# A change to a kernel

A Trainium2 kernel in Tile. Each change is traced through the code before it is run; then its result is given, and at the end why.

## The inputs

From the reference program:

~~~python
D_MODEL = 2048
BATCH = 1
SEQ = 256
DEPTH = 2
GRID_W = 64
POOL_WINDOWS = (2, 4, 8, 16)
POOL_GROUPS = 4
POOL_GROUP_W = D_MODEL // 16
POOL_W = POOL_GROUPS * POOL_GROUP_W
ATT_HEAD_DIM = 128
ATT_HEADS = (D_MODEL - POOL_W) // ATT_HEAD_DIM
ATT_KV_HEADS = 4
ATT_GROUP = ATT_HEADS // ATT_KV_HEADS
Q_W = ATT_HEADS * ATT_HEAD_DIM
KV_W = ATT_KV_HEADS * ATT_HEAD_DIM
Q_BLOCK = 128
ROPE_THETA = 10000.0
AB_IN_W = POOL_W + Q_W + 2 * KV_W
AB_OUT_W = POOL_W + Q_W
MLSTM_HEADS = 8
MLSTM_HEAD_DIM = D_MODEL // MLSTM_HEADS
MLSTM_W = MLSTM_HEADS * MLSTM_HEAD_DIM
MLSTM_CHUNK = 64
C_IN_W = 4 * MLSTM_W + 4 * MLSTM_HEADS
FORGET_BIAS = 3.0
D_FF = 5632
CONV_WIDTH = 3
NORM_EPS = 1e-6
kernel_name = "hybrid_pool_gqa_mlstm_convffn_encoder"
_drawn_inputs = setup_inputs
def setup_inputs(seed: int = 0) -> dict:
    key = jax.random.key(seed)
    ks = jax.random.split(key, 20)
    n_even = (DEPTH + 1) // 2
    n_odd = DEPTH // 2
    f32 = jnp.float32
    def dense(k, shape, fan_in):
        return jax.random.normal(k, shape, f32) * (fan_in ** -0.5)
    def gain(k, shape):
        return 1.0 + 0.02 * jax.random.normal(k, shape, f32)
    x = jax.random.normal(ks[0], (BATCH, SEQ, D_MODEL), f32)
    norm_mix = gain(ks[1], (DEPTH, D_MODEL))
    norm_ffn = gain(ks[2], (DEPTH, D_MODEL))
    w_in_ab = dense(ks[3], (n_even, D_MODEL, AB_IN_W), D_MODEL)
    pool_w = dense(ks[4], (n_even, POOL_GROUPS, POOL_GROUP_W, POOL_GROUP_W), POOL_GROUP_W)
    pool_scale = gain(ks[5], (n_even, POOL_W))
    q_norm = gain(ks[6], (n_even, ATT_HEAD_DIM))
    k_norm = gain(ks[7], (n_even, ATT_HEAD_DIM))
    w_out_ab = dense(ks[8], (n_even, AB_OUT_W, D_MODEL), AB_OUT_W)
    w_in_c = dense(ks[9], (n_odd, D_MODEL, C_IN_W), D_MODEL)
    gate_base = jnp.array([0.0, FORGET_BIAS, 0.0, FORGET_BIAS], f32)[None, :, None]
    b_gate_c = (gate_base + 0.1 * jax.random.normal(ks[10], (n_odd, 4, MLSTM_HEADS), f32)).reshape(
        n_odd, 4 * MLSTM_HEADS
    )
    h_norm_c = gain(ks[11], (n_odd, MLSTM_W))
    w_out_c = dense(ks[12], (n_odd, MLSTM_W, D_MODEL), MLSTM_W)
    w_up = dense(ks[13], (DEPTH, D_MODEL, 2 * D_FF), D_MODEL)
    conv_w = dense(ks[14], (DEPTH, CONV_WIDTH, 2 * D_FF), CONV_WIDTH)
    conv_b = 0.02 * jax.random.normal(ks[15], (DEPTH, 2 * D_FF), f32)
    w_down = dense(ks[16], (DEPTH, D_FF, D_MODEL), D_FF)
    return {
        "x": x,
        "norm_mix": norm_mix,
        "norm_ffn": norm_ffn,
        "w_in_ab": w_in_ab,
        "pool_w": pool_w,
        "pool_scale": pool_scale,
        "q_norm": q_norm,
        "k_norm": k_norm,
        "w_out_ab": w_out_ab,
        "w_in_c": w_in_c,
        "b_gate_c": b_gate_c,
        "h_norm_c": h_norm_c,
        "w_out_c": w_out_c,
        "w_up": w_up,
        "conv_w": conv_w,
        "conv_b": conv_b,
        "w_down": w_down,
    }
def setup_inputs(seed=0):
    import zlib
    import numpy as np
    out = dict(_drawn_inputs(seed))
    spreads = {}
    factors = {'pool_scale': 4.151,
     'q_norm': 8.0,
     'k_norm': 8.0,
     'h_norm_c': 23.05,
     'norm_ffn': 3.138,
     'conv_b': 3.208}
    for name, (base, spread) in spreads.items():
        noise = np.random.default_rng([zlib.crc32(name.encode()), seed]).standard_normal(out[name].shape)
        drawn = base * np.exp(spread * noise) if base else spread * noise
        out[name] = jnp.asarray(drawn.astype(out[name].dtype))
    for name, factor in factors.items():
        out[name] = (out[name] * factor).astype(out[name].dtype)
    return out
~~~

## The kernel

This version passes the check below. Parts that the changes do not touch are left out, as marked.

~~~python
from contextlib import ExitStack
import numpy as np
import concourse.bass as bass
import concourse.tile as tile
from concourse import mybir
from concourse._compat import with_exitstack
F32 = mybir.dt.float32
F32R = mybir.dt.float32r
AF = mybir.ActivationFunctionType
ALU = mybir.AluOpType
AX = mybir.AxisListType
PSUM = bass.MemoryType.PSUM
P = 128
D = 2048
S = 256
KT = D // P
# ... lines 17 to 25 left out
MD = 256
DFF = 5632
FT = DFF // P
FCH = [4, 8, 8, 8, 8, 8]
CH = 8
NEG = -1.0e30
NGATE = 96 + 8
WARM = 5
ATT_PARTS = [[4 + h for h in range(8)], [0, 1, 2, 3], [4 + h for h in range(8, 12)]]
ML_PARTS = [list(range(12)), list(range(12, 16))]
NG = 4 * KT
NB = D // 512
C_ID = 0
C_ONE = C_ID + P
C_CONV = C_ONE + P
C_PSC = C_CONV + 2 * 88 * 4
C_HN = C_PSC + 4
NC_ALL = C_HN + 16
A_QN = 0
A_COS = A_QN + 512
A_PW = A_COS + 512
A_INV = A_PW + 512
NC_ATT = A_INV + 1024
M_MSK = 0
M_BG = M_MSK + 512
NC_ML = M_BG + 1
class Stream:
    def __init__(self, nc, wpool, spool, srcs, load_ahead, split_ahead):
        self.nc, self.wpool, self.spool, self.srcs = nc, wpool, spool, srcs
# ... lines 55 to 73 stand in the diff
            then and then(c // n)
        self.hl[i] = hl
        self.n_split += 1
    def ahead(self, i, split=None):
        n = len(self.srcs)
        while self.n_load < min(n, i + self.la + 1):
            if self.n_load >= self.n_split + self.la - self.sa + 1:
                self.split()
            self.load()
        while self.n_split < min(n, i + (self.sa if split is None else split) + 1):
            self.split()
    def next(self):
        i = self.at
        self.ahead(i)
        self.at += 1
        return self.hl.pop(i)
class Weave:
    def __init__(self):
        self.t, self.q = 0.0, []
        self.free = {"pr": 2, "pt": 2, "qt": 2}
    def add(self, gen, delay=0.0):
        self.q.append([self.t + delay, gen])
    def wait(self, ready):
        while not ready():
            yield None
    def take(self, tag):
        yield from self.wait(lambda: self.free[tag])
        self.free[tag] -= 1
    def _run(self, e):
        try:
            d = next(e[1])
# ... lines 105 to 108 left out
        return d is not None
    def tick(self, dt):
        self.t += dt
        for e in list(self.q):
            if e[0] <= self.t and self._run(e):
                break
    def until(self, done):
        while not done():
            ran = False
            for e in sorted(self.q, key=lambda e: e[0]):
                self.t = max(self.t, e[0])
                ran = self._run(e)
                if ran:
                    break
            assert ran, "no task can run"
@with_exitstack
def trunk(ctx: ExitStack, tc: tile.TileContext, gx, xT, xn, call, catt, cml, weights, out):
# ... lines 126 to 131 left out
    actp = pool("act", 1)
# ... lines 133 to 137 left out
    mmp = pool("mm", 2, space=PSUM)
    psp = pool("ps", 4, space=PSUM)
    cst = cp.tile([P, NC_ALL], F32, tag="call", name="cst")
    gcol = cp.tile([P, NG], F32, tag="gcol", name="gcol")
    a_x = actp.tile([P, KT, S], F32, tag="B1", name="xT")
    x = xp.tile([P, 2, D], F32, tag="x", name="x")
    st = Stream(nc, wp, sp, weights, 5, 2)
    gx0 = actp.tile([P, NG + 2 * S], F32, tag="B0", name="gx0")
    ctx.enter_context(tc.manual_schedule(engines={mybir.EngineType.PE}))
    first = ExitStack()
    first.enter_context(tc.manual_schedule(engines={
# ... lines 149 to 151 left out
    st.load(2)
    st.load(2)
    for i in range(2, 8):
        nc.sync.dma_start(a_x[:, 2 * i : 2 * i + 2, :], xT[:, 2 * i - 2 : 2 * i, :])
        st.n_load < 5 and st.load()
    wv = Weave()
    ident = cst[:, C_ID : C_ID + P]
    ones = cst[:, C_ONE : C_ONE + P]
    def gain(n, k):
        c = n * KT + k
        return gcol[:, c : c + 1]
    def mm(out_, lhsT, rhs, start, stop):
        pe.matmul(out_, lhsT, rhs, start=start, stop=stop, skip_group_check=True)
    def rsqrt(ss, n, scale, name):
        t = smp.tile([P, n], F32, tag=f"rv{n}", name=f"rv_{name}")
        v.tensor_scalar(t, ss, scale, EPS, ALU.mult, ALU.add)
# ... lines 168 to 172 left out
        v.tensor_scalar(e, e, -0.5, 1.5, ALU.mult, ALU.add)
# ... lines 174 to 179 left out
    wps = psp.tile([P, 512], F32, tag="ps", name="wps")
    wact = smp.tile([P, 8], F32, tag="qss", name="wact")
    a.activation(wact, mhalf, AF.Copy)
    for i in range(WARM):
        pe.matmul(wps[:, :256], warm[:, :P], warm, start=True, stop=True, skip_group_check=True)
    class Norm:
        def __init__(self, n):
            self.n = n
            self.xx = actp.tile([P, KT, 2, S], F32R, tag="A", name=f"xx{n}")
            self.ss = smp.tile([P, 2, NB], F32, tag="nss", name=f"nss{n}")
            self.blocks, self.R, self.rcol = 0, None, None
        def at(self, k):
            wv.until(lambda: self.blocks > k // 4)
            return self.xx[:, k]
        def add(self, b):
            self.squares(b)
            wv.add(self.block(b), 3.0)
        def block(self, b):
            for k in (4 * b, 4 * b + 2):
                tr = psp.tile([P, 2, S], F32, tag="ps", name=f"xt{self.n}_{k}")
                for j in range(2):
                    for t in range(2):
                        c = (k + j) * P
                        pe.transpose(tr[:, j, t * P : t * P + P], x[:, t, c : c + P], ident)
# ... lines 204 to 221 left out
        def finish(self):
            n = self.n
            yield from wv.wait(lambda: self.blocks == NB)
            s2 = smp.tile([P, 2], F32, tag="nsum", name=f"nsum{n}")
            v.tensor_reduce(s2, self.ss, AX.X, ALU.add)
            self.rcol = rsqrt(s2, 2, 1.0 / D, f"n{n}")
            yield 2.5
            if n % 2 == 0:
                rr = dram.tile([2, P], F32, tag="rr", name=f"rr{n}")
                g.dma_start(rr.rearrange("t p -> p t"), self.rcol)
                R = sm1.tile([P, S], F32, tag="R", name=f"R{n}")
                g.dma_start(R.rearrange("p (t q) -> p t q", t=2), rr.unsqueeze(0).to_broadcast([P, 2, P]))
                self.R = R
                return
            dg = sm1.tile([P, 2, P], F32, tag="dg", name=f"dg{n}")
            for t in range(2):
                v.tensor_scalar_mul(dg[:, t, :], ident, self.rcol[:, t : t + 1])
            yield 1.0
            pr = psp.tile([P, 512], F32, tag="ps", name=f"npr{n}")
            mm(pr[:, 0:S], ones, dg.rearrange("p a b -> p (a b)"), True, True)
            R = sm1.tile([P, S], F32, tag="R", name=f"R{n}")
            v.tensor_copy(R, pr[:, 0:S])
            self.R = R
    def stat_group(act, kts, name):
        ps = mmp.tile([P, 2, 2, S], F32, tag="mm", name=name)
        stat_part(ps, act, kts, True, True)
        return ps
    def stat_part(ps, act, kts, first, last):
        n = len(kts)
        hl = None
        for i, k in enumerate(kts):
            if i % 4 == 0:
                hl = st.next()
            src = act(k)
            c = (i % 4) * 2 * P
            for m in range(2):
                mm(ps[:, m].rearrange("p a b -> p (a b)"), hl[:, 0, c + m * P : c + m * P + P],
                   src.rearrange("p a b -> p (a b)"), first and i == 0, False)
            for m in range(2):
                mm(ps[:, m, 1, :], hl[:, 1, c + m * P : c + m * P + P], src[:, 0, :], False,
                   last and i == n - 1)
            wv.tick(0.645)
    def mov_part(ps, act, kts, first, last):
        n = len(kts)
        hl = None
        for i, k in enumerate(kts):
            if i % 2 == 0:
                hl = st.next()
            src, c = act(k), i % 2 * 512
            wh, wl = hl[:, 0, c : c + 512], hl[:, 1, c : c + 512]
            for t in range(2):
                xh, xl = (src[:, j, t * P : t * P + P] for j in range(2))
                mm(ps[:, t], xh, wh, first and i == 0, False)
                mm(ps[:, t], xh, wl, False, False)
                mm(ps[:, t], xl, wh, False, last and i == n - 1)
            wv.tick(1.29)
    def mov_group(act, name, width=512, before=None, after=None):
        ps = mmp.tile([P, 2, 512 if width > 256 else width], F32, tag="mm", name=name)
        per = CH * P // width
        hl = None
        for k in range(KT):
            if k % per == 0:
                before and before(k)
                hl = st.next()
                after and after(k)
            src = act(k)
# ... lines 288 to 291 left out
            for t, i, j in terms:
                first, last = k == 0 and (width > 256 or t == 0), k == KT - 1 and (width > 256 or t == 1)
# ... lines 294 to 297 left out
    def gather(tp, ps, name):
        tb = tp.tile([P, 2, S], F32, tag="tb", name=f"tb_{name}")
        a.copy(tb, ps[:, :, 1, :])
        v.tensor_add(tb, ps[:, :, 0, :], tb)
        return tb
    def bc(ap, n):
        return ap.unsqueeze(1).to_broadcast([ap.shape[0], n, ap.shape[1]])
    def residual(ps, b, eng=None):
        for t in range(2):
            xs = x[:, t, b * 512 : b * 512 + 512]
            v.tensor_add(xs, xs, ps[:, t])
    def out_proj(cat, norm, name, parts, ready):
        pss = [mmp.tile([P, 2, 512], F32, tag="mm", name=f"op{name}_{i}") for i in range(2)]
        for i, kts in enumerate(parts):
# ... lines 312 to 316 left out
                ps = mmp.tile([P, 2, 512], F32, tag="mm", name=f"op{name}_{b}")
# ... lines 318 to 322 left out
    def attention_layer(norm, nxt):
        with ExitStack() as es:
            def lp(name, bufs):
                return es.enter_context(tc.tile_pool(name=name, bufs=bufs, reuse_waits="tile"))
            kp, tp, t1p = lp("att_c", 1), lp("att_t", 2), lp("att_1", 1)
# ... lines 328 to 331 left out
            def block(ps, ti, dst, name):
# ... lines 333 to 351 left out
                def scales():
                    s3 = ss.rearrange("p (t h) -> p t h", t=2)
# ... lines 354 to 361 left out
                if name == "k":
                    yield from wv.wait(lambda: norm.blocks == NB)
# ... lines 364 to 371 left out
                for h2 in range(2):
                    if name != "k":
                        yield from wv.take("qt")
                    tr = psp.tile([P, 2, S], F32, tag="ps", name=f"tr_{name}{h2}")
# ... lines 376 to 388 left out
            def head(h, qt, hh, kt, vt, rq):
                yield from wv.take("pr")
                kv = h // GROUP
                sc = psp.tile([P, 2, S], F32, tag="ps", name=f"sc{h}")
# ... lines 393 to 415 left out
                tr = psp.tile([P, 2, S], F32, tag="ps", name=f"ptr{h}")
# ... lines 417 to 423 left out
                yield from wv.wait(lambda: "v" in done)
                wv.free["pt"] += 1
                ov = psp.tile([P, 2, S], F32, tag="ps", name=f"ov{h}")
# ... lines 427 to 436 left out
            def xx(k):
# ... lines 438 to 453 left out
            def tables(k):
# ... lines 455 to 459 left out
                if k == 14:
                    for i in range(4):
                        gn = kc[:, A_QN + i * P : A_QN + (i + 1) * P]
                        tr = kc[:, A_COS + (i % 2) * 2 * P : A_COS + (i % 2 + 1) * 2 * P]
# ... lines 464 to 469 left out
            def q_block(ps, qb, gap):
                yield from wv.wait(lambda: qb == 0 or f"q{qb - 1}" in done)
                qt = []
                def dst(i):
                    qt.append(tp.tile([P, 2, 2, S], F32R, tag="qt", name=f"qt{qb}{i}"))
# ... lines 475 to 482 left out
            def pool_group(ps, g2):
# ... lines 484 to 514 left out
                py = psp.tile([P, 2, S], F32, tag="ps", name=f"py{g2}")
                for j in range(2):
                    mm(py[:, j, :], pw[:, 2 * g2 + j, :], pad[:, j, :S], True, True)
                for j in range(2):
                    c = cat(2 * g2 + j)
                    scale = cst[:, C_PSC + 2 * g2 + j : C_PSC + 2 * g2 + j + 1]
# ... lines 521 to 526 left out
            srcs = [(j, gx0[:, NG + j * S : NG + j * S + S], gx0[:, j : j + 1]) for j in range(2)]
# ... lines 528 to 562 left out
    def mlstm_layer(norm, nxt):
        with ExitStack() as es:
            def lp(name, bufs):
                return es.enter_context(tc.tile_pool(name=name, bufs=bufs, reuse_waits="tile"))
            kp, tp, t1p = lp("ml_c", 1), lp("ml_t", 2), lp("ml_1", 1)
# ... lines 568 to 572 left out
            def xx(k):
# ... lines 574 to 577 left out
            def gates(ps):
# ... lines 579 to 585 left out
                tr = psp.tile([P, S], F32, tag="ps", name="gtr")[:NGATE]
# ... lines 587 to 591 left out
                rb = t1p.tile([40, 4, S], F32, tag="at", name="rows_b")
                la, le, ll, B, gg, M, E, on = (r[:, j, :] for r in (ra, rb) for j in range(4))
# ... lines 594 to 613 left out
                cols = psp.tile([P, 2, 2, 40], F32, tag="ps", name="cols")
# ... lines 615 to 625 left out
            def scaled(ps, name, scale):
                u = gather(tp, ps, name)
                v.scalar_tensor_tensor(u, u, scale, bc(norm.R, 2), ALU.mult, ALU.mult)
                r = tp.tile([P, 2, 2, S], F32R, tag=name[0] + "hl", name=f"hl_{name}")
                a.copy(r[:, 0], u)
# ... lines 631 to 636 left out
            up = kc[:, M_MSK + 2 * P : M_MSK + 3 * P]
            masks = [low, upz, zlow, up]
            def head(h, q, kk, vt, hh):
                yield from wv.wait(lambda: gate)
# ... lines 641 to 646 left out
                for (t, d, c, n, o), mk in zip(blocks, masks):
                    v.scalar_tensor_tensor(arg[:, o : o + n], G[:, d, c : c + n], mc[:, 0, h, t, d : d + 1],
                                           mk, ALU.subtract, ALU.min)
                a.activation(arg, arg, AF.Exp)
                yield 5.5
                qk = psp.tile([P, 2, S], F32, tag="ps", name=f"qk{h}")
                for t in range(2):
                    for e in range(2):
                        q_h, q_l = (q[:, i, e, t * P : t * P + P] for i in range(2))
                        mm(qk[:, t, :], q_h, kk[:, 0, e, :], t == 0 and e == 0, False)
                        mm(qk[:, t, :], q_h, kk[:, 1, e, :], False, False)
                        mm(qk[:, t, :], q_l, kk[:, 0, e, :], False, t == 1 and e == 1)
                den = smp.tile([P, 4], F32, tag="den", name=f"den{h}")
                for i, (t, d, c, n, o) in enumerate(blocks):
                    v.scalar_tensor_tensor(arg[:, o : o + n], qk[:, t, c : c + n], 1.0, arg[:, o : o + n],
                                           ALU.mult, ALU.mult, accum_out=den[:, i : i + 1])
                r = smp.tile([P, 4], F32, tag="denr", name=f"denr{h}")
                v.scalar_tensor_tensor(r, den, -1.0, den, ALU.mult, ALU.max)
                v.tensor_max(r, r, mc[:, 1, h].rearrange("p t d -> p (t d)"))
                v.reciprocal(r, r)
                A = t1p.tile([P, 2, S], F32, tag="Amat", name=f"A{h}")
                v.tensor_scalar_mul(A[:, 0, :], arg[:, P : 3 * P], r[:, 1:2])
                v.scalar_tensor_tensor(A[:, 0, 0:P], arg[:, 0:P], r[:, 0:1], A[:, 0, 0:P], ALU.mult, ALU.add)
                v.tensor_scalar_mul(A[:, 1, :], arg[:, 3 * P : 5 * P], r[:, 2:3])
                v.scalar_tensor_tensor(A[:, 1, P:S], arg[:, 5 * P : 6 * P], r[:, 3:4], A[:, 1, P:S],
                                       ALU.mult, ALU.add)
                yield 5.0
                tr = psp.tile([P, 2, S], F32, tag="ps", name=f"atr{h}")
                for s_ in range(2):
                    for t in range(2):
                        pe.transpose(tr[:, s_, t * P : t * P + P], A[:, t, s_ * P : s_ * P + P], ident)
                at = t1p.tile([P, 2, 2, S], F32R, tag="at", name=f"at{h}")
                a.copy(at[:, 0], tr)
                v.tensor_sub(at[:, 1], tr, at[:, 0].bitcast(F32))
                yield 3.2
                av = psp.tile([P, 2, MD], F32, tag="ps", name=f"av{h}")
                for t in range(2):
                    for s_ in range(2):
                        a_h, a_l = (at[:, i, s_, t * P : t * P + P] for i in range(2))
                        vh, vl = (vt[:, i, s_, hh * MD : hh * MD + MD] for i in range(2))
                        mm(av[:, t, :], a_h, vh, t == 0 and s_ == 0, False)
                        mm(av[:, t, :], a_h, vl, False, False)
                        mm(av[:, t, :], a_l, vh, False, t == 1 and s_ == 1)
                ss = smp.tile([P, 2], F32, tag="hss", name=f"hss{h}")
                hn = tp.tile([P, 2, MD], F32, tag="hn", name=f"hn{h}")
# ... lines 692 to 694 left out
                for t in range(2):
                    a.activation(hn[:, t, :], av[:, t, :], AF.Copy, scale=r[:, t : t + 1])
                hns[h] = hn
            def gated(ps, heads):
                og = t1p.tile([P, 2, len(heads) * MD], F32, tag="og", name=f"og{heads[0]}")
                for t in range(2):
                    a.activation(og[:, t, :], ps[:, t, :], AF.Exp, scale=nrcol[:, t : t + 1])
                yield 1.2
                for i, h in enumerate(heads):
                    o = og[:, :, i * MD : i * MD + MD]
                    v.tensor_scalar_add(o, o, 1.0)
                    for t in range(2):
                        tc.keep_in_program_order(v.reciprocal(o[:, t], o[:, t]))
                        yield 2.5
                    yield from wv.wait(lambda: h in hns)
                    hn = hns[h]
                    tc.keep_in_program_order(v.tensor_mul(hn, hn, o))
                    yield 4.5
                    tr = psp.tile([P, 2, S], F32, tag="ps", name=f"htr{h}")
                    for e in range(2):
                        for t in range(2):
                            pe.transpose(tr[:, e, t * P : t * P + P], hn[:, t, e * P : e * P + P], ident)
                    for e in range(2):
                        c = cat(2 * h + e)
                        gn = cst[:, C_HN + 2 * h + e : C_HN + 2 * h + e + 1]
                        a.activation(c[:, 0, :], tr[:, e, :], AF.Copy, scale=gn)
                        v.scalar_tensor_tensor(c[:, 1, :], tr[:, e, :], gn, c[:, 0, :].bitcast(F32),
                                               ALU.mult, ALU.subtract)
                    done.add(h)
            hns, done = {}, set()
            wv.add(norm.finish(), 6.0)
            for hp in range(MH // 2):
                vf = t1p.tile([P, 2, 512], F32, tag="vf", name=f"mvf{hp}")
                for c, n in ((0, MD + 32), (MD, MD)) if hp == 0 else ((0, 512),):
                    ps = mov_group(xx, f"mv{hp}_{c}", n)
                    if hp + c == 0:
                        wv.until(lambda: norm.rcol is not None)
                        wv.add(gates(ps))
                    n = min(n, 512 if hp else MD)
                    for t in range(2):
                        a.activation(vf[:, t, c : c + n], ps[:, t, :n], AF.Copy, scale=norm.rcol[:, t : t + 1])
                vt = t1p.tile([P, 2, 2, 512], F32R, tag="vt", name=f"mvt{hp}")
                a.copy(vt[:, 0], vf)
                v.tensor_sub(vt[:, 1], vf, vt[:, 0].bitcast(F32))
                if hp == 0:
                    nrcol = kp.tile([P, 2], F32, tag="nrcol", name="nrcol")
                    v.tensor_scalar_mul(nrcol, norm.rcol, -1.0)
                for hh in range(2):
                    h = 2 * hp + hh
                    q = scaled(stat_group(xx, list(range(KT)), f"mq{h}"), f"q{h}", MD ** -0.5)
                    kk = scaled(stat_group(xx, list(range(KT)), f"mk{h}"), f"k{h}", 1.0)
                    wv.add(head(h, q, kk, vt, hh))
                wv.add(gated(mov_group(xx, f"mo{hp}"), [2 * hp, 2 * hp + 1]))
            def ready(i):
                wv.until(lambda: set(range(6 + 2 * i)) <= done)
            out_proj(cat, nxt, "1", ML_PARTS, ready)
    def ffn_layer(layer, norm, nxt):
        with ExitStack() as es:
# ... lines 753 to 768 stand in the diff
                    a.activation(y[:, j, :], u[:, j, :], AF.Identity, scale=cw(tl, 1), bias=cw(tl, 3))
                    v.scalar_tensor_tensor(y[:, j, 1:S], u[:, j, 0 : S - 1], cw(tl, 0), y[:, j, 1:S],
# ... lines 771 to 781 stand in the diff
                n = len(kts)
                def terms(i, k, hl):
                    t, c0, c1 = parts[i]
                    ps = pss[i][:, : c1 - c0]
                    wh, wl = (hl[:, j, k % 2 * 512 + c0 : k % 2 * 512 + c1] for j in range(2))
                    xh, xl = (gt[:, k, j, t * P : t * P + P] for j in range(2))
                    mm(ps, xh, wh, k == kts[0], False)
                    mm(ps, xh, wl, False, False)
                    mm(ps, xl, wh, False, k == kts[-1])
                for k in kts[:-2]:
                    if k % 2 == 0:
                        hl = st.next()
                    for i in range(2):
                        terms(i, k, hl)
                hl = st.next()
                for i, (t, c0, c1) in enumerate(parts):
                    for k in kts[-2:]:
                        terms(i, k, hl)
# ... lines 800 to 829 stand in the diff
    norms.append(Norm(2))
    ffn_layer(0, norms[1], norms[2])
    norms.append(Norm(3))
    mlstm_layer(norms[2], norms[3])
    ffn_layer(1, norms[3], None)
def _stat(w, kts):
    k = len(kts)
    t = w.reshape(k, P, 2, P)[:, :, :, :]
    return t.reshape(k // 4, 4, P, 2, P).transpose(0, 2, 1, 3, 4).reshape(k // 4, P, CH * P)
def _mov(w):
    return w.reshape(-1, 2, P, 512).transpose(0, 2, 1, 3).reshape(-1, P, CH * P)
def _out_chunks(w, parts):
    t = w.reshape(KT, P, D)
    def some(kts, c):
        return _mov(t[kts][:, :, c : c + 512].reshape(len(kts) * P, 512))
    out = [some(kts, c) for kts in parts for c in (0, 512)]
    return np.concatenate(out + [some(sum(parts, []), c) for c in range(1024, D, 512)])
def _att_chunks(w_in, w_out):
    pool_w, q_w = 512, HEADS * HD
    cols = [pool_w + q_w, pool_w, pool_w + q_w + 512, pool_w + 512, pool_w + 1024]
    a = [_mov(w_in[:, c : c + 512]) for c in cols]
    a += [_stat(w_in[:, c : c + 256], range(KT)) for c in (0, 256)]
    return np.concatenate(a), _out_chunks(w_out, ATT_PARTS)
def _ml_chunks(w_in, w_out):
    a = []
    for hp in range(MH // 2):
        c = 2 * D + hp * 512
        a.append(_mov(w_in[:, c : c + 512]) if hp else _stat(w_in[:, c + MD : c + 512], range(KT)))
        for h in (2 * hp, 2 * hp + 1):
            for part in (0, 1):
                c = part * D + h * MD
                a.append(_stat(w_in[:, c : c + 256], range(KT)))
        wo = w_in[:, 3 * D + hp * 512 : 3 * D + hp * 512 + 512]
        a.append(_mov(wo))
    return np.concatenate(a), _out_chunks(w_out, ML_PARTS)
def _up_chunks(w):
    t = w.reshape(KT // 4, 4, P, 2, FT, P)
    return np.ascontiguousarray(t.transpose(4, 0, 2, 1, 3, 5)).reshape(FT * (KT // 4), P, CH * P)
def _down_chunks(w):
    out, k0 = [], 0
    for n in FCH:
        rows = w[k0 * P : (k0 + n) * P]
# ... lines 872 to 888 stand in the diff
    row = np.repeat(np.arange(rows), GRID_W).astype(np.float32)
    col = np.tile(np.arange(GRID_W), rows).astype(np.float32)
    half = HD // 2
    inv = (1.0 / (np.float32(THETA) ** (np.arange(0, half, 2, dtype=np.float32) / np.float32(half)))).astype(np.float32)
    ar, ac = row[:, None] * inv[None, :], col[:, None] * inv[None, :]
    ang = np.concatenate([ar, ar, ac, ac], axis=-1).astype(np.float32)
    cos, sin = np.cos(ang), np.sin(ang)
    sign = np.tile(np.repeat(np.array([-1.0, 1.0], np.float32), 32), 2)
    sin = sin * sign[None, :]
    cs = np.stack([cos.reshape(2, P, HD), sin.reshape(2, P, HD)])
    cs = cs.transpose(2, 0, 1, 3).reshape(P, 512).astype(np.float32)
    t = np.arange(S)
    cnt = np.stack([np.clip(t + w // 2, 0, S) - np.clip(t - w // 2, 0, S) for w in WINDOWS])
    invc = np.broadcast_to((np.float32(1.0) / cnt.astype(np.float32)).reshape(1, -1), (P, 4 * S))
    i = np.arange(P)
    low = np.where(i[None, :] <= i[:, None], 0.0, NEG).astype(np.float32)
    up = np.where(i[None, :] >= i[:, None], 0.0, NEG).astype(np.float32)
    z = np.zeros((P, P), np.float32)
    masks = np.concatenate([z, low, up, z], axis=1)
    return cs, invc, masks
def kernel(**inputs):
    import concourse.bacc as _bacc
    from concourse.bass_utils import run_bass_kernel_spmd as _run
    f32 = np.float32
    i = {k: np.ascontiguousarray(val) for k, val in inputs.items()}
    cs, invc, masks = _constants()
    def per_part(vec):
        return vec.reshape(-1, P).T
    gains = np.concatenate(
        [per_part(i[n][l]) for l in range(2) for n in ("norm_mix", "norm_ffn")], axis=1)
    conv = []
    for l in range(2):
        parts = [per_part(i["conv_w"][l, j]) for j in range(3)] + [per_part(i["conv_b"][l])]
        conv.append(np.stack(parts, axis=2).reshape(P, 88 * 4))
    call = np.concatenate(
        [np.eye(P, dtype=f32), np.ones((P, P), f32)] + conv
        + [per_part(i["pool_scale"][0]), per_part(i["h_norm_c"][0])], axis=1)
    assert call.shape[1] == NC_ALL
    def rolled(vec):
        return vec.reshape(2, 2, 32)[:, ::-1].reshape(HD)
    def rep(vec):
        return np.broadcast_to(vec.reshape(1, -1), (P, vec.size))
    qn, kn = i["q_norm"][0], i["k_norm"][0]
    catt = np.concatenate(
        [rep(qn), rep(rolled(qn)), rep(kn), rep(rolled(kn)), cs,
         i["pool_w"][0].transpose(1, 0, 2).reshape(P, 512), invc], axis=1)
    assert catt.shape[1] == NC_ATT
    bgate = np.zeros((2, 2, 32), f32)
    bgate[:, :, :MH] = i["b_gate_c"][0].reshape(2, 2, MH).transpose(1, 0, 2)
    cml = np.concatenate([masks, bgate.reshape(P, 1)], axis=1)
    wgate = i["w_in_c"][0][:, 4 * D :].reshape(KT, P, 2, 2, MH).transpose(1, 0, 3, 2, 4).reshape(P, KT, 32)
    wv0 = i["w_in_c"][0][:, 2 * D : 2 * D + MD].reshape(KT, P, MD).transpose(1, 0, 2)
    m_g = np.concatenate([wv0, wgate], axis=2).reshape(P, KT * (MD + 32))
    a_in, a_out = _att_chunks(i["w_in_ab"][0], i["w_out_ab"][0])
    m_in, m_out = _ml_chunks(i["w_in_c"][0], i["w_out_c"][0])
    xT = i["x"][0].T.reshape(KT, P, S).transpose(1, 0, 2)
    arrays = {
        "gx": np.concatenate([gains, xT[:, 0:2].reshape(P, 2 * S)], axis=1), "xT": xT[:, 2:],
        "xn": i["x"][0].reshape(2, P, D).transpose(1, 0, 2),
        "call": call, "catt": catt, "cml": cml, "m_g": m_g,
        "a_in": a_in, "a_out": a_out, "m_in": m_in, "m_out": m_out,
    }
# ... lines 951 to 956 stand in the diff
    o = nc.dram_tensor("out", (P, 2, D), F32, kind="ExternalOutput").ap()
# ... lines 958 to 965 stand in the diff
    with tile.TileContext(nc, schedule_with_timeline_sim=True) as tc:
        trunk(tc, t["gx"], t["xT"], t["xn"], t["call"], t["catt"], t["cml"], weights, o)
    r = _run(nc, [{f"in_{k}": val for k, val in arrays.items()}], core_ids=[0])
    y = r.results[0]["out"]
    return np.ascontiguousarray(y.transpose(1, 0, 2)).reshape(1, S, D)
~~~

## The check

Each version is built for the chip and then run in the instruction-level simulator with its race detector on. The run must end, and the outputs must be finite and agree with the reference within bounds. A version can fail by a data race, a semaphore race, a deadlock, NaN or inf, wrong values, a read of memory that it has not written, or a refusal by the build. The simulator fills memory that was never written with NaN and refuses most reads of bytes that still belong to an earlier tile. Tile gives a tile its slot at its first write; tiles of one tag take their slots in the order in which the code first writes them, while other ready work may be reordered; a deadlock over slots is found when the kernel is built.

## Change 1, to the kernel above

~~~diff
--- before.py
+++ after.py
@@ -55,19 +55,34 @@
         self.la, self.sa = load_ahead, split_ahead
         self.w, self.hl = {}, {}
         self.n_load = self.n_split = self.at = 0
+        self.more = None
+    def home(self, i, raw):
+        if self.more is None or i >= self.more[2]:
+            return self.wpool if raw else self.spool
+        return ((self.wpool if i % 7 < 6 else self.more[0]) if raw else
+                (self.spool if i % 5 < 4 else self.more[1]))
     def load(self, pieces=1):
         i = self.n_load
-        width = self.srcs[i].shape[-1]
+        src = self.srcs[i]
+        kind, src, plus = src if isinstance(src, tuple) else ("plain", src, None)
+        width = src.shape[-1]
         n = width // pieces
-        w = self.wpool.tile([P, CH * P], F32, tag="w", name=f"w{i}")
+        w = self.home(i, True).tile([P, CH * P], F32, tag="w", name=f"w{i}")
         for c in range(0, width, n):
-            self.nc.sync.dma_start(w[:, c : c + n], self.srcs[i][:, c : c + n])
-        self.w[i] = w, n, width
+            self.nc.sync.dma_start(w[:, c : c + n], src[:, c : c + n])
+        if plus is not None:
+            self.nc.gpsimd.dma_start(w[:, :width], plus, accum_op=ALU.add)
+        self.w[i] = w, n, width, kind
         self.n_load += 1
     def split(self, then=None):
         i = self.n_split
-        w, n, width = self.w.pop(i)
-        hl = self.spool.tile([P, 2, CH * P], F32R, tag="hl", name=f"hl{i}")
+        w, n, width, kind = self.w.pop(i)
+        hl = self.home(i, False).tile([P, 2, CH * P], F32R, tag="hl", name=f"hl{i}")
+        if kind == "one":
+            self.one = w
+        if kind == "two":
+            self.nc.vector.tensor_add(w[:, 0:512], w[:, 0:512], self.one[:, 0:512])
+            self.nc.vector.tensor_add(w[:, 512:1024], w[:, 512:1024], w[:, 0:512])
         for c in range(0, width, n):
             (self.nc.vector.tensor_copy if i + c == 0 else self.nc.scalar.copy)(hl[:, 0, c : c + n], w[:, c : c + n])
             self.nc.vector.tensor_sub(hl[:, 1, c : c + n], w[:, c : c + n], hl[:, 0, c : c + n].bitcast(F32))
@@ -753,16 +768,13 @@
             def lp(name, bufs):
                 return es.enter_context(tc.tile_pool(name=name, bufs=bufs, reuse_waits="tile"))
             tp = lp(f"ff{layer}", 2)
+            xsp = cp1 = lp(f"fs{layer}", 1)
             def cw(tl, j):
                 c = C_CONV + layer * 88 * 4 + tl * 4 + j
                 return cst[:, c : c + 1]
             def xx(k):
                 return norm.at(k)
-            def up(f, gt, i):
-                ps = stat_group(xx, list(range(KT)), f"up{layer}_{f}")
-                wv.until(lambda: norm.R is not None)
-                u = gather(tp, ps, f"up{layer}_{f}")
-                v.tensor_mul(u, u, bc(norm.R, 2))
+            def tail(u, f, gt, i):
                 y = tp.tile([P, 2, S], F32, tag="y", name=f"y{layer}_{f}")
                 for j in range(2):
                     tl = f + j * FT
@@ -771,11 +783,110 @@
                                            ALU.mult, ALU.add)
                     v.scalar_tensor_tensor(y[:, j, 0 : S - 1], u[:, j, 1:S], cw(tl, 2), y[:, j, 0 : S - 1],
                                            ALU.mult, ALU.add)
-                s_ = tp.tile([P, S], F32, tag="silu", name=f"s{layer}_{f}")
-                a.activation(s_, y[:, 0, :], AF.Silu)
+                s_ = y[:, 0, :]
+                a.activation(s_, s_, AF.Silu)
                 v.tensor_mul(s_, s_, y[:, 1, :])
                 a.copy(gt[:, i, 0, :], s_)
                 v.tensor_sub(gt[:, i, 1, :], s_, gt[:, i, 0, :].bitcast(F32))
+            def up(f, gt, i):
+                ps = mmp.tile([P, 2, 2, S], F32, tag="mm", name=f"up{layer}_{f}")
+                for q in range(KT // 4):
+                    stat_part(ps, xx, list(range(4 * q, 4 * q + 4)), q == 0, q == KT // 4 - 1)
+                    yield
+                wv.until(lambda: norm.R is not None)
+                u = gather(tp, ps, f"up{layer}_{f}")
+                v.tensor_mul(u, u, bc(norm.R, 2))
+                tail(u, f, gt, i)
+            def sums():
+                vv = actp.tile([P, KT, S], F32, tag="B1", name=f"v{layer}")
+                for h in range(2):
+                    ks = slice(8 * h, 8 * h + 8)
+                    v.tensor_add(vv[:, ks], norm.xx[:, ks, 0, :].bitcast(F32), norm.xx[:, ks, 1, :].bitcast(F32))
+                    yield 5.0
+                    q = vv[:, ks].rearrange("p (a k) (t c) -> p a k t c", k=2, t=2)
+                    a11, a21, a12, a22 = (q[:, :, k, t, :] for k in range(2) for t in range(2))
+                    hi = sx[:, :, 4 * h : 4 * h + 4, 0, :]
+                    lo = sx[:, :, 4 * h : 4 * h + 4, 1, :]
+                    s1, s2, s3, s4 = (lo[:, j].bitcast(F32) for j in range(4))
+                    v.tensor_sub(s1, a21, a22)
+                    v.tensor_add(s3, a11, a21)
+                    yield 3.0
+                    v.scalar_tensor_tensor(s2, s1, -1.0, a11, ALU.mult, ALU.subtract)
+                    v.tensor_sub(s4, s3, a12)
+                    v.tensor_sub(s4, s4, a22)
+                    yield 4.0
+                    for j in range(4):
+                        a.copy(hi[:, j], lo[:, j].bitcast(F32))
+                        v.tensor_sub(lo[:, j], lo[:, j].bitcast(F32), hi[:, j].bitcast(F32))
+                        yield 2.0
+            def product(bank, act, w, c, first, last):
+                (xh, xl), (wh, wl) = act, (w[:, j, c : c + 512] for j in range(2))
+                mm(bank, xh, wh, first, False)
+                mm(bank, xh, wl, False, False)
+                mm(bank, xl, wh, False, last)
+                wv.tick(0.68)
+            def block_of(k, t):
+                return [norm.xx[:, k, j, t * P : t * P + P] for j in range(2)]
+            def sum_of(j, p):
+                return [sx[:, j, p, i, :] for i in range(2)]
+            def quads(fs, gt, i0, name):
+                banks = {}
+                m = KT // 2
+                for p in range(m):
+                    ends = p == 0, p == m - 1
+                    for k in range(3):
+                        hl = st.next()
+                        if p == 0:
+                            if k == 0:
+                                two = mmp.tile([P, 2, 512], F32, tag="mm", name=f"p13_{name}")
+                                banks[1], banks[3] = two[:, 0], two[:, 1]
+                            else:
+                                for j in ((5, 7), (6, 4))[k - 1]:
+                                    banks[j] = psp.tile([P, 512], F32, tag="ps", name=f"p{j}_{name}")
+                        left = ((1, block_of(2 * p, 0)), (3, sum_of(3, p))), \
+                            ((5, sum_of(0, p)), (7, sum_of(2, p))), ((6, sum_of(1, p)), (4, block_of(2 * p + 1, 1)))
+                        for n, (j, act) in enumerate(left[k]):
+                            product(banks[j], act, hl, n * 512, *ends)
+                        if p == m - 1 and k == 0:
+                            c12 = cp1.tile([P, 512], F32, tag="c12", name=f"c12_{name}")
+                            a.copy(c12, banks[1])
+                        if p == m - 1 and k == 2:
+                            c12, c21, c22 = decode(banks, c12, name)
+                            wv.add(finish(c12, c22, fs[2:], gt, i0 + 2, name), 7.0)
+                        yield
+                for p in range(0, m, 2):
+                    hl = st.next()
+                    for n in range(2):
+                        product(banks[1], block_of(2 * (p + n) + 1, 0), hl, n * 512, False, p + n == m - 1)
+                    if p == m - 2:
+                        c11 = cp1.tile([P, 512], F32, tag="c11", name=f"c11_{name}")
+                        a.activation(c11, banks[1], AF.Copy, scale=norm.rcol[:, 0:1])
+                        wv.add(finish(c11, c21, fs[:2], gt, i0, name), 4.0)
+                    yield
+            def decode(banks, c12, name):
+                r1 = norm.rcol[:, 1:2]
+                c21 = cp1.tile([P, 512], F32, tag="c21", name=f"c21_{name}")
+                c22 = cp1.tile([P, 512], F32, tag="c22", name=f"c22_{name}")
+                v.tensor_add(c12, c12, banks[6])
+                v.tensor_add(c21, c12, banks[7])
+                a.activation(c21, c21, AF.Copy, scale=r1)
+                a.activation(c12, c12, AF.Copy, scale=n0)
+                v.scalar_tensor_tensor(c12, banks[3], n0, c12, ALU.mult, ALU.add)
+                v.scalar_tensor_tensor(c12, banks[5], n0, c12, ALU.mult, ALU.add)
+                v.scalar_tensor_tensor(c22, banks[5], r1, c21, ALU.mult, ALU.add)
+                v.scalar_tensor_tensor(c21, banks[4], r1, c21, ALU.mult, ALU.subtract)
+                return c12, c21, c22
+            def finish(top, bottom, fs, gt, i0, name):
+                for n, f in enumerate(fs):
+                    tr = psp.tile([P, 2, S], F32, tag="ps", name=f"tr{layer}_{f}")
+                    for j in range(2):
+                        for t, src in enumerate((top, bottom)):
+                            c = (2 * j + n) * P
+                            pe.transpose(tr[:, j, t * P : t * P + P], src[:, c : c + P], ident)
+                    u = tp.tile([P, 2, S], F32, tag="tb", name=f"tb_{layer}_{f}")
+                    a.copy(u, tr)
+                    tail(u, f, gt, i0 + n)
+                    yield 2.5
             def down_end(gt, b, kts):
                 parts = [(0, 0, 512), (1, 0, 512)]
                 pss = [psp.tile([P, 512], F32, tag="ps", name=f"end{i}") for i in range(2)]
@@ -800,30 +911,47 @@
                     xs = x[:, t, b * 512 + c0 : b * 512 + c1]
                     v.tensor_add(xs, xs, pss[i][:, : c1 - c0])
                     nc.sync.dma_start(out[:, t, b * 512 + c0 : b * 512 + c1], xs)
-            def down(c, gt, last):
+            def down(c, gt, b):
                 kts = list(range(FCH[c]))
-                for b in range(NB):
-                    if last and nxt is None and b == NB - 1:
-                        down_end(gt, b, kts)
-                        break
-                    ps = mmp.tile([P, 2, 512], F32, tag="mm", name=f"dn{layer}_{c}_{b}")
-                    mov_part(ps, lambda k: gt[:, k], kts, True, True)
-                    residual(ps, b)
-                    if last and nxt is None:
-                        nc.sync.dma_start(out[:, :, b * 512 : b * 512 + 512], x[:, :, b * 512 : b * 512 + 512])
-                    elif last:
-                        nxt.add(b)
+                last = c == len(FCH) - 1
+                if last and nxt is None and b == NB - 1:
+                    down_end(gt, b, kts)
+                    return
+                ps = mmp.tile([P, 2, 512], F32, tag="mm", name=f"dn{layer}_{c}_{b}")
+                for k in range(0, len(kts), 2):
+                    mov_part(ps, lambda k: gt[:, k], kts[k : k + 2], k == 0, k == len(kts) - 2)
+                    if k < len(kts) - 2:
+                        yield
+                residual(ps, b)
+                if last and nxt is None:
+                    nc.sync.dma_start(out[:, :, b * 512 : b * 512 + 512], x[:, :, b * 512 : b * 512 + 512])
+                elif last:
+                    nxt.add(b)
+                yield
             wv.add(norm.finish(), 4.0)
-            f, gts = 0, []
-            for c, n in enumerate(FCH):
-                gt = actp.tile([P, 8, 2, S], F32R, tag=f"B{c % 2}", name=f"g{layer}_{c}")
-                gts.append(gt)
-                for i in range(n):
-                    up(f, gt, i)
-                    f += 1
-                if c:
-                    down(c - 1, gts[c - 1], False)
-            down(len(FCH) - 1, gts[-1], True)
+            sx = xsp.tile([P, 4, KT // 2, 2, P], F32R, tag="sx", name=f"sx{layer}")
+            n0 = xsp.tile([P, 1], F32, tag="n0", name=f"n0_{layer}")
+            def sums_ready():
+                yield from wv.wait(lambda: norm.R is not None)
+                v.tensor_scalar_mul(n0, norm.rcol[:, 0:1], -1.0)
+                yield from sums()
+            wv.add(sums_ready(), 8.0)
+            st.la, st.sa, st.more = 7, 3, (lp(f"fw{layer}", 1), lp(f"fh{layer}", 1), st.at + len(_ffn_plan()))
+            gts, run = {}, {}
+            for step in _ffn_plan():
+                kind, c = step[:2]
+                if kind != "d" and c not in gts:
+                    gts[c] = actp.tile([P, 8, 2, S], F32R, tag=f"B{c % 2}", name=f"g{layer}_{c}")
+                key = step[:3]
+                if key not in run:
+                    f0 = sum(FCH[:c])
+                    run[key] = (up(f0 + step[2], gts[c], step[2]) if kind == "n" else
+                                down(c, gts[c], step[2]) if kind == "d" else
+                                quads([f0 + 4 + j for j in range(4)], gts[c], 4, f"{layer}_{c}"))
+                next(run[key], None)
+            for e in run.values():
+                assert next(e, None) is None
+            st.la, st.sa, st.more = 5, 2, None
     norms = [Norm(0), None]
     norms[1] = Norm(1)
     attention_layer(norms[0], norms[1])
@@ -872,17 +1000,67 @@
         out += [_mov(rows[:, c : c + 512]) for c in range(0, D, 512)]
         k0 += n
     return np.concatenate(out)
-def _ffn_order():
-    seq, u, d = [], 0, 0
+def _ffn_plan():
+    plan = []
     for c, n in enumerate(FCH):
-        seq += [("u", u + i) for i in range(4 * n)]
-        u += 4 * n
+        whole = n - 4 if c else n
+        fill = [("n", c, i) for i in range(whole)]
         if c:
-            m = FCH[c - 1] // 4 * 8
-            seq += [("d", d + i) for i in range(m)]
-            d += m
-    m = FCH[-1] // 4 * 8
-    seq += [("d", d + i) for i in range(m)]
+            down = [("d", c - 1, b) for b in range(NB)]
+            fill = fill[:2] + down[:1] + fill[2:3] + down[1:2] + fill[3:] + down[2:]
+        slots = []
+        for e in fill:
+            slots += [e] * (4 if e[0] == "n" else FCH[e[1]] // 2)
+        if not c:
+            plan += slots
+            continue
+        m, late = KT // 2, c == len(FCH) - 1
+        here = [[] for _ in slots]
+        if c > 1:
+            for k in range(4):
+                here[k + 1].append(("s", c - 1, 0))
+        first, end = (0, len(slots)) if c == 1 else (8, len(slots)) if not late else (6, 24)
+        for k in range(3 * m):
+            here[first + k * (end - first) // (3 * m)].append(("s", c, 0))
+        if late:
+            for k in range(4):
+                here[end + k].append(("s", c, 0))
+        for e, extra in zip(slots, here):
+            plan += [e] + extra
+    for b in range(NB):
+        plan += [("d", len(FCH) - 1, b)] * (FCH[-1] // 2)
+    return plan
+def _quad_chunks(w):
+    out = []
+    for c in range(1, len(FCH)):
+        f = sum(FCH[:c]) + FCH[c] - 4
+        t = w.reshape(KT // 2, 2, P, 2, FT, P)[:, :, :, :, f : f + 4]
+        t = t.reshape(KT // 2, 2, P, 2, 2, 2, P).transpose(0, 1, 4, 2, 3, 5, 6).reshape(KT // 2, 2, 2, P, 512)
+        b11, b12, b21, b22 = (t[:, k, n] for k in range(2) for n in range(2))
+        def two(l, r):
+            return np.concatenate([l, r], axis=2)
+        out.append(np.stack([two(b11, b22), two(b12, b12), two(b22, b21)], axis=1))
+        out.append(two(b21[0::2], b21[1::2])[:, None])
+    n = len(FCH) - 1
+    return (np.ascontiguousarray(np.concatenate(out[0::2]).reshape(n, KT // 2, 3, P, CH * P)),
+            np.ascontiguousarray(np.concatenate(out[1::2]).reshape(n, KT // 4, P, CH * P)))
+def _ffn_order(up, dn, qm, qe):
+    pos, seq = {}, []
+    d0 = [sum(FCH[:c]) // 2 * NB for c in range(len(FCH))]
+    for step in _ffn_plan():
+        kind, c, i = step
+        n = pos.get(step, 0)
+        pos[step] = n + 1
+        if kind == "n":
+            seq.append(up[(sum(FCH[:c]) + i) * 4 + n])
+        elif kind == "d":
+            seq.append(dn[d0[c] + i * (FCH[c] // 2) + n])
+        elif n < 3 * (KT // 2):
+            p, k = n // 3, n % 3
+            w = [qm[c - 1, p, j] for j in range(3)]
+            seq.append((w[0], ("one", w[1], w[0]), ("two", w[2], None))[k])
+        else:
+            seq.append(qe[c - 1, n - 3 * (KT // 2)])
     return seq
 def _constants():
     rows = S // GRID_W
@@ -951,6 +1129,7 @@
     for l in range(2):
         arrays[f"up{l}"] = _up_chunks(i["w_up"][l])
         arrays[f"dn{l}"] = _down_chunks(i["w_down"][l])
+        arrays[f"qm{l}"], arrays[f"qe{l}"] = _quad_chunks(i["w_up"][l])
     arrays = {k: np.ascontiguousarray(val) for k, val in arrays.items()}
     nc = _bacc.Bacc("TRN2", target_bir_lowering=False, num_devices=1)
     t = {k: nc.dram_tensor(f"in_{k}", val.shape, F32, kind="ExternalInput").ap() for k, val in arrays.items()}
@@ -958,8 +1137,7 @@
     def chunks(name):
         return [t[name][j] for j in range(arrays[name].shape[0])]
     def ffn(l):
-        u, d = chunks(f"up{l}"), chunks(f"dn{l}")
-        return [(u if w == "u" else d)[j] for w, j in _ffn_order()]
+        return _ffn_order(chunks(f"up{l}"), chunks(f"dn{l}"), t[f"qm{l}"], t[f"qe{l}"])
     n = 3 * (MD + 32)
     vg = [t["m_g"][:, c : min(c + n, m_g.shape[1])] for c in range(0, m_g.shape[1], n)]
     weights = chunks("a_in") + chunks("a_out") + ffn(0) + vg + chunks("m_in") + chunks("m_out") + ffn(1)
~~~

### Trace

1. The diff, hunk by hunk.
- `Stream`: gains `more`, `home`, kinds ("plain", "one", "two") and a GpSimd accumulate DMA into a `w` tile. Tags `w` and `hl` are spread over two pools each.
- `ffn_layer` head: a new pool `fs`; `up` is cut into `tail` and a new generator `up`; the Silu works in place in `y`.
- New `sums` (tag `B1`, tile `sx`), `product`, `quads` (one `mm` tile and four `ps` banks), `decode` and `finish` (tags `ps`, `tb`).
- `down` becomes a generator for one `b`. The layer body is driven by `_ffn_plan()`, with `gts` on `B0`/`B1`.
- Host side: `_ffn_plan`, `_quad_chunks`, `_ffn_order`, arrays `qm` and `qe`.

2. Stream: is the held `one` tile safe? "two" stands at most two places after "one" in the stream, since `here` puts at least one "s" step in each slot from `first` up to `end`. With `la` 7 and `sa` 3, `load` needs `n_load < n_split + 5`, otherwise a split comes first. When index o+7 is loaded, n_split is at least o+3, so the split of "two" at o+2 is already in the code. The counts of `wpool` and `spool` are in left-out lines.

3. The accumulate DMA: `self.nc.gpsimd.dma_start(w[:, :width], plus, accum_op=ALU.add)` follows the sync load of the same bytes. The Trainium skill's DMA page says accumulate is for the GpSimd queue only, and that such a DMA must wait for the earlier writer's semaphore. Both accesses name one Tile tile, so the write-after-write dependency supplies that wait. Both sides are fp32 and [128, 1024].

4. Is the algebra right? Weight columns are j*256 + m*128 + c, which matches `c = (2 * j + n) * P` in `finish`. "one" holds (b11+b12, b12+b22). "two" holds b11+b12+b22 and, from the second add, b11+b12+b21+b22. The sums are s1 = a21-a22, s2 = a22-a21-a11, s3 = a11+a21, s4 = s3-a12-a22.
M1+M6+M7 = a22(b11+b12+b22) - a21·b11. M4 minus that is a22·b21 + a21·b11 = C21. M5 plus it is a21·b12 + a22·b22 = C22. The negated sum -(M1+M6) - M3 - M5 reduces to a11·b12 + a12·b22 = C12. `banks[1]` later adds a12·b21, giving C11. The values agree.

5. PSUM accumulation in `quads`: every bank gets start=True at p = 0 only. `banks[1]` and `banks[3]` are the two separate 2 KiB halves of one `mm` tile. The copy to `c12` reads `banks[1]` before the b21 products extend it with start=False. A read does not alter the written-bits, and Tile orders the copy before the next matmul on that bank.

6. Generators against the plan: does each `next` do what its slot promises? `quads` has 8·3 yields plus 4, hence 28, and the plan gives 24 + 4 "s" steps; each step's work stands before its yield.
`down` with 8 tiles has the trips k = 0, 2, 4, 6. It yields after the first three; on the fourth `next` it passes `if k < len(kts) - 2`, runs `residual(ps, b)` and then yields. The plan gives FCH//2 = 4 entries, so the residual lies inside the fourth.

7. `up` is different:
`for q in range(KT // 4):` / `stat_part(...)` / `yield`, and only after the loop `gather`, `v.tensor_mul` and `tail(u, f, gt, i)`.
KT // 4 = 4. The first `next` runs q = 0 and stops. The second and third run q = 1 and 2. The fourth runs q = 3 and stops at the yield in the loop. `slots += [e] * (4 if e[0] == "n" else ...)` gives each "n" key exactly 4 entries. Who makes the fifth call? `next(run[key], None)` is called once per plan step, so none comes there. Only `for e in run.values(): assert next(e, None) is None` resumes it, after the whole plan. That call returns the default and the assert holds, so nothing is reported while tracing this loop. Every plain `gather` and `tail` thus stands in the code after all products and all `down` steps.

8. What that does to `mm`, which has 2 buffers. In chunk 0, `up` 0 writes one slot and `up` 1 the other. Neither tile can be released before its gather, because a release depends on all accessors of the tile. `up` 2 writes a third `mm` tile, and its matmul must wait for a slot.
Could the scheduler pull the gather of `up` 0 forward? Only PE is under the printed manual schedule, and that gather runs on ScalarE and VectorE, so reordering is conceivable. But its first write is to `tb`, and `finish` also writes tag `tb` from the same `tp`: `u = tp.tile([P, 2, S], F32, tag="tb", ...)`. `quads` of chunk 1 queues those `finish` tasks, and ticks run them during the plan, so their `tb` tiles are written in the code before any gather. Same-tag first writes keep code order.
The cycle: the `up` 2 matmul waits for the gather of `up` 0; that gather waits behind the `finish` copies into `tb`; those copies need PE transposes of chunk-1 products; PE is in program order with `up` 2 ahead of them. No instruction on the ring can go.

9. A second result of the same yield: `down(0, ...)` runs in the plan in chunk 1 and reads `gt[:, k]` of `gts[0]`. All four entries of that tile are written only by `tail` calls of "n" steps, now at the end. So these reads come before any write of the tile in the code. In later chunks entries 4 to 7 are written by `finish` and entries 0 to 3 are not. If slots were no obstacle, this would be a read of unwritten memory. On PE these reads stand after `up` 2, so the stall is met first in order; whether tracing itself objects to such a read cannot be told from the printed lines.

10. Remaining places, with times from the out-projection's end. The printed waits put `sums` at about 33 for the first half and 57 for the second; `quads` needs them near 45 and 93, so `sx` is written in time. Four `ps` banks are held from p = 0, k = 2. In chunk 5 (start 6) the second transpose of chunk 4's last `finish` falls about 7 after its `quads` ends, while the new banks 6 and 4 are first written near 10.5, so four slots suffice there. For the last chunk, `finish` fills entries 4 to 7 before `down` reads them.

11. Weighing. The algebra, the chunk order and the accumulate DMA hold. The extra yield after the last `stat_part` of `up` is certain on every schedule, because the plan has exactly as many steps as the generator has yields. Its first effect is that the third `mm` tile can get no slot, a cycle over slots that the build finds. The unwritten `gts` reads rank second. The forecast is a deadlock at build.

Verdict before the run: it deadlocks (chance of passing: 2 in 100).

### Result

The version deadlocked.

~~~text
DeadlockException: Deadlock detected!
Tile hl94_2709 (needed by I-2710, InstTensorCopy from kernel.py::87) is waiting for a slot of tag 'hl' of pool 'fh0' (bufs=1); all of that tag's slots are held by hl89_2594.
Tile w104_2845 (needed by I-2846, InstDMACopy from kernel.py::72) is waiting for a slot of tag 'w' of pool 'fw0' (bufs=1); all of that tag's slots are held by w97_2684.
Tile up0_2_2637 (needed by I-2643, InstMatmult from kernel.py::179) is waiting for a slot of tag 'mm' of pool 'mm' (bufs=2); all of that tag's slots are held by up0_0_2416, up0_1_2547.
Tile hl93_2686 (needed by I-2687, InstTensorCopy from kernel.py::87) is waiting for a slot of tag 'hl' of pool 'wsplit' (bufs=4); all of that tag's slots are held by hl88_2571, hl90_2618, hl91_2640, hl92_2663.
Tile w100_2754 (needed by I-2755, InstDMACopy from kernel.py::72) is waiting for a slot of tag 'w' of pool 'wraw' (bufs=6); all of that tag's slots are held by w93_2592, w94_2616, w95_2638, w96_2661, w98_2707, w99_2731.
If the tiles on a line above must be live at the same time, raise bufs= for their tag or give some of them another tag.
  line 1144, in kernel: with tile.TileContext(nc, schedule_with_timeline_sim=True) as tc:
~~~

## Trying a fix

Steps 7 and 8 found it: `up0_0_2416` and `up0_1_2547` hold both `mm` slots and `up0_2_2637` at I-2643 waits, since no gather stands among the plan's steps. The full `hl` and `w` tags follow from that. The fourth `next` must run through `tail`, as `down` already does.

~~~diff
--- before.py
+++ after.py
@@ -793,5 +793,6 @@
                 for q in range(KT // 4):
                     stat_part(ps, xx, list(range(4 * q, 4 * q + 4)), q == 0, q == KT // 4 - 1)
-                    yield
+                    if q < KT // 4 - 1:
+                        yield
                 wv.until(lambda: norm.R is not None)
                 u = gather(tp, ps, f"up{layer}_{f}")
~~~

The fourth `next` now runs `gather` and `tail`, so each `up` tile frees its `mm` slot before the next is written, beside the one that `quads` holds. It also puts the `gts` writes before the `down` reads of step 9. `gts[1]` now follows `vv` on `B1` in chunk 1, by when the reads of `vv` stand in the code. The remaining risk is a second fault in the four `ps` slots or the weight pools, which the deadlock hid. Chance of passing: 88 in 100.

The patched version was refused by the build.

~~~text
DOES NOT COMPILE: [INTERNAL_ERROR] [NCC_INLA001] Unhandled exception with message: === BIR verification failed ===
Reason: Instruction output is consumed by FP32r matmult I-2914 but is not rounded to FP32r
Instruction: I-2597
Opcode: TensorTensor
Instruction Source: (TensorTensor: I-2597)Source Kernel "kernel:"File "kernel.py",line 812
Output index: 0
Argument AP:
Access Pattern: [[8192,128],[256,4],[1,128]]
Offset: 128
Memory Location: {sx0_2407}@SB<0,173248>(128x32768)#Internal DebugInfo: <sx0_2407||[128, 4, 8, 2, 128]>
[cut]
~~~

### A second try, on top of the first

The first try's cause held: the deadlock is gone and a fault that it hid shows. I-2597 writes `sx0_2407` at offset 128 with steps 256 and 1 over counts 4 and 128: that is `lo[:, 0]` for h = 0, so `v.tensor_sub(s1, a21, a22)`. The change's line `s1, s2, s3, s4 = (lo[:, j].bitcast(F32) ...)` uses half of an F32R tile as fp32 scratch. Its writes are unrounded, and the verifier refuses them because matmul I-2914 consumes that tile, although `lo` is rounded later. The message is cut after the memory location. The sums need fp32 scratch; rounding them there would lose the low part. `vv` is F32, its four blocks are dead afterwards, and five in-place operations turn them into the sums, so no new space is taken.

~~~diff
--- before.py
+++ after.py
@@ -809,16 +809,15 @@
                     hi = sx[:, :, 4 * h : 4 * h + 4, 0, :]
                     lo = sx[:, :, 4 * h : 4 * h + 4, 1, :]
-                    s1, s2, s3, s4 = (lo[:, j].bitcast(F32) for j in range(4))
-                    v.tensor_sub(s1, a21, a22)
-                    v.tensor_add(s3, a11, a21)
+                    v.tensor_add(a12, a12, a22)
+                    v.tensor_sub(a22, a21, a22)
                     yield 3.0
-                    v.scalar_tensor_tensor(s2, s1, -1.0, a11, ALU.mult, ALU.subtract)
-                    v.tensor_sub(s4, s3, a12)
-                    v.tensor_sub(s4, s4, a22)
+                    v.tensor_add(a21, a11, a21)
+                    v.scalar_tensor_tensor(a11, a22, -1.0, a11, ALU.mult, ALU.subtract)
+                    v.tensor_sub(a12, a21, a12)
                     yield 4.0
-                    for j in range(4):
-                        a.copy(hi[:, j], lo[:, j].bitcast(F32))
-                        v.tensor_sub(lo[:, j], lo[:, j].bitcast(F32), hi[:, j].bitcast(F32))
-                        yield 2.0
+                    for j, s_ in enumerate((a22, a11, a21, a12)):
+                        a.copy(hi[:, j], s_)
+                        v.tensor_sub(lo[:, j], s_, hi[:, j].bitcast(F32))
+                        yield 1.0
             def product(bank, act, w, c, first, last):
                 (xh, xl), (wh, wl) = act, (w[:, j, c : c + 512] for j in range(2))
~~~

Every write into `sx` is now a copy or subtraction with an F32R output, and the four sums keep their values but for the order of one subtraction. `vv` lives longer on `B1`, up to the last split; the shorter yield puts that near 46, before the first write of `gts[1]` near 56. The other printed F32R tiles take F32R writes. Left is a fault that only the simulator can show, such as one in the weight stream. Chance of passing: 76 in 100.

The patched version passed the check.

The run confirms both patches together in the simulator; the patched version was not run on a chip. The first cures the deadlock, and the second takes the fp32 scratch out of `sx`. It gives up an earlier release of `vv` on `B1`; the shortened `yield 1.0` was not tested alone. "near 46" and "near 56" are hand estimates that rest on left-out lines, and the run does not confirm them. The first try placed the remaining risk in the `ps` slots or the weight pools; the fault that the deadlock hid lay in `sx`. The second try's sentence on the other F32R tiles rests partly on left-out lines, since the writes of `xx` and `qt` are not printed; the passing build bears it out.

## Why change 1 failed

Tile frees a slot only after all accessors of its tile. Before the change, `up` called `stat_group` and then its gather within one call, so the read of each `mm` tile stood in the code before the next `up`.

The second fault has its rule from the build's own message: an instruction such as this TensorTensor, whose output an FP32r matmul consumes, must round that output to FP32r. A later rounded write of the same bytes did not satisfy the verifier, so unrounded scratch belongs in an F32 tile. Before the change the fp32 `u` tile served as such scratch in `scaled`, for one, with the split going to a separate F32R tile.

On a chip. The build stops while the instructions are being ordered, so no program exists and nothing reaches a chip.

The trace in hindsight. The forecast of a deadlock was right, and steps 7 and 8 decided it. The trace did not foresee the second fault: step 4 checks the algebra of the sums, but no step asks which dtype their scratch writes carry into `sx`. The deadlock hid it.

The result settles step 9's doubt: tracing did not stop on the unwritten `gts` reads, since the deadlock was reported instead. The patched version does not have that fault, because `tail` runs within the fourth call. Step 2's unseen pool counts are now printed: `wraw` 6 and `wsplit` 4. Step 8's `tb` link stays likely. Step 10's times for `sums` and the `ps` slots rested on a hand estimate, with lines left out.

To carry over. When a function becomes a generator driven by a fixed plan, count its yields against its plan entries and check that the code after the last yield, which frees its PSUM tile and writes its result, is reached by a planned call rather than by a final drain. Do not write unrounded fp32 scratch into a tile that an FP32r matmul reads, even where a rounded write follows.
